# Differential and latent attention layer with a gated feed-forward block

A Trainium2 kernel in Tile, and a series of changes to it. Each change is traced through the code, then its result is given.

The kernel normalises and projects 592 tokens, runs eight differential and eight latent attention heads, mixes them through `w_out`, and applies a gated feed-forward block. Most fp32 matmul operands are split into an F32R high part and a low part, and `mm3` forms products in three matmul passes that accumulate in PSUM. In the attention phase the pools `pj`, `pss`, `pst` and `pso` hold 4, 2, 1 and 1 of the eight PSUM banks. Python generators run as streams: `Streams.run` picks the lowest-ranked ready one, and `take` and `give` decide when a stream may issue work for a bank. `keep_in_program_order` pins PE in that phase, and V, S and Q from `e.ordered = True` until `e.ordered = False`, to the order of issue, while Tile adds the semaphores and slot waits.

## The inputs

The reference program's inputs, by name, type and shape:

~~~text
x_prompt: float32 [1, 512, 2048]
x_sample: float32 [1, 64, 2048]
cache_diff_k: float32 [1, 1, 128, 8, 2, 64]
cache_diff_v: float32 [1, 1, 128, 8, 128]
cache_mla_ckv: float32 [1, 1, 128, 256]
cache_mla_krope: float32 [1, 1, 128, 64]
meta_tokens: float32 [16, 2048]
rel_bias: float32 [32, 8]
norm_attn_g: float32 [1, 2048]
w_in: float32 [1, 2048, 3904]
diff_lambda: float32 [1, 4, 64]
diff_subln_g: float32 [1, 128]
mla_q_norm_g: float32 [1, 512]
mla_w_uq: float32 [1, 512, 1536]
mla_kv_norm_g: float32 [1, 256]
mla_w_ukv: float32 [1, 256, 2048]
w_out: float32 [1, 2048, 2048]
norm_ffn_g: float32 [1, 2048]
ffn_w_gate: float32 [1, 2048, 5632]
ffn_w_up: float32 [1, 2048, 5632]
ffn_w_down: float32 [1, 5632, 2048]
final_norm_g: float32 [2048]
~~~

## The kernel

This version passes the check below. Parts that the changes do not touch are left out, as marked.

~~~python
import itertools
import math
from contextlib import ExitStack
import numpy as np
import concourse.bass as bass
import concourse.tile as tile
from concourse import mybir
from concourse._compat import with_exitstack
F32 = mybir.dt.float32
F32R = mybir.dt.float32r
AF = mybir.ActivationFunctionType
ALU = mybir.AluOpType
AX = mybir.AxisListType
PSUM = bass.MemoryType.PSUM
DRAM = bass.MemoryType.DRAM
P = 128
D = 2048
KC = D // P
SEQ, NM, NS, PAST = 512, 16, 64, 128
OWN = NS + NM
TQ = SEQ + NS
T = NM + TQ
TH = T // 2
TP = T + PAST
QH = TQ // 2
TPH = TP // 2
H = 8
DH = 64
QL, KVL = 512, 256
FF = 5632
FC = FF // P
EPS = 1e-6
LAM_INIT = 0.8 - 0.6 * math.exp(-0.3 * 0)
MLA_SCALE = (128 + 64) ** -0.5
BIG = 2.0**100
NREL = 656
OFF_K, OFF_V, OFF_CQ, OFF_CKV, OFF_KR = 1024, 2048, 3072, 3584, 3840
WR_BUFS, WH_BUFS, Z_BUFS, OT_BUFS = 2, 2, 3, 4
HELD = 2
class Streams:
    def __init__(self):
        self.now = 0.0
        self.live = []
        self.slots = {}
    def bank(self, name, bufs):
        self.slots[name] = [0.0] * bufs
    def take(self, name):
        free = self.slots[name]
        while not free or free[0] > self.now:
            yield max(free[0] - self.now, 0.01) if free else 0.1
        free.pop(0)
    def give(self, name, delay):
        self.slots[name].append(self.now + delay)
        self.slots[name].sort()
    def spawn(self, rank, gen, after=()):
        e = dict(rank=rank, gen=gen, ready=self.now, after=list(after), done=False)
        self.live.append(e)
        return e
    def run(self):
        while self.live:
            free = [e for e in self.live if all(a["done"] for a in e["after"])]
            ready = [e for e in free if e["ready"] <= self.now]
            if not ready:
                self.now = min(e["ready"] for e in free)
                continue
            e = min(ready, key=lambda e: e["rank"])
            try:
                y = next(e["gen"])
            except StopIteration:
                e["done"] = True
                self.live.remove(e)
                continue
            if isinstance(y, list):
                e["after"] = y
            else:
                e["after"], e["ready"] = [], self.now + y
class OrderedTensorEngine:
    def __init__(self, tc, streams):
        self.tc, self.streams, self.pe = tc, streams, tc.nc.tensor
    def matmul(self, out, lhsT, rhs, start, stop):
        n = int(np.prod(rhs.shape[1:]))
        self.streams.now += max(n, 256) * (0.00042 if rhs.dtype == F32R else 0.00168)
        self.tc.keep_in_program_order(self.pe.matmul(out, lhsT, rhs, start=start, stop=stop))
    def transpose(self, out, in_, identity):
        self.streams.now += 0.11
        self.tc.keep_in_program_order(self.pe.transpose(out, in_, identity))
class Engine:
    def __init__(self, tc, engine):
        self.tc, self.engine, self.ordered = tc, engine, False
    def __getattr__(self, name):
        issue = getattr(self.engine, name)
        def call(*args, **kwargs):
            ins = issue(*args, **kwargs)
            return self.tc.keep_in_program_order(ins) if self.ordered else ins
# ... lines 95 to 103 left out
):
    nc = tc.nc
    V, S, Q, G = Engine(tc, nc.vector), Engine(tc, nc.scalar), Engine(tc, nc.sync), nc.gpsimd
    st = Streams()
    PE = OrderedTensorEngine(tc, st)
    cp = ctx.enter_context(tc.tile_pool(name="cp", bufs=1))
    dp = ctx.enter_context(tc.tile_pool(name="dp", bufs=1, space=DRAM))
    wp_cm = tc.tile_pool(name="wp", bufs=2)
    wp = wp_cm.__enter__()
    S.preload_act_table_set("natural_log_exp_and_others")
    def load(dst, src):
        Q.dma_start(dst, src)
    def store(dst, src):
        Q.dma_start(dst, src)
    def const(name, shape, src):
        t = cp.tile(shape, F32, name=name)
        load(t, src)
        return t
    ident = const("ident", [P, P], c_ident)
    def f32(ap):
        return ap.bitcast(F32)
    def sub_lo(lo, src, hi):
        V.tensor_tensor(lo, src, f32(hi), op=ALU.subtract)
    def split(hi, lo, src):
        S.activation(hi, src, AF.Copy)
        sub_lo(lo, src, hi)
    def split_scaled(hi, lo, src, g):
        S.activation(hi, src, AF.Copy, scale=g)
        V.scalar_tensor_tensor(lo, src, g, f32(hi), op0=ALU.mult, op1=ALU.subtract)
# ... lines 133 to 138 left out
    def weights(src, kcs, cols, pool=None):
        pool = pool or wp
        wr = pool.tile([P, kcs, cols], F32, name="wr", tag="wr", bufs=WR_BUFS)
        load(wr, src)
        wh = pool.tile([P, kcs, cols], F32R, name="wh", tag="wh", bufs=WH_BUFS)
        wl = pool.tile([P, kcs, cols], F32R, name="wl", tag="wl", bufs=WH_BUFS)
        split(wh, wl, wr)
        return wh, wl
    def mm3(outs, wh, wl, xh, xl, start, stop):
        n = len(outs)
        for p, (w, x) in enumerate(((wh, xh), (wh, xl), (wl, xh))):
            for i in range(n):
                PE.matmul(outs[i], w, x[i], start=start and p == 0, stop=stop and p == 2)
    def halves(ap):
        n = ap.shape[1] // 2
        return [ap[:, 0:n], ap[:, n:2 * n]]
    def project(ps, wsrc, xs):
        n = xs[0][0].shape[1] // 2
        for hf in range(2):
            wh, wl = weights(
                wsrc[hf * 8 * P:(hf + 1) * 8 * P, :].rearrange("(k p) c -> p k c", p=P), 8, P)
            for k in range(8):
                kc = hf * 8 + k
                mm3([ps[:, 0, 0:n], ps[:, 1, 0:n]], wh[:, k, :], wl[:, k, :],
                    halves(xs[kc][0]), halves(xs[kc][1]), kc == 0, kc == KC - 1)
                yield 0
    def project_stacked(ps, wsrc, xs):
        n = xs[0][0].shape[1] // 2
        for hf in range(2):
            wr = wp.tile([P, 8, P], F32, name="wr", tag="wr", bufs=WR_BUFS)[:, :, 0:DH]
            load(wr, wsrc[hf * 8 * P:(hf + 1) * 8 * P, :].rearrange("(k p) c -> p k c", p=P))
            w = wp.tile([P, 8, P], F32R, name="wh", tag="wh", bufs=WH_BUFS)
            split(w[:, :, 0:DH], w[:, :, DH:P], wr)
            for k in range(8):
                kc = hf * 8 + k
                for j, x in enumerate(xs[kc]):
                    for i, xi in enumerate(halves(x)):
                        PE.matmul(ps[:, i, 0:n], w[:, k, :], xi, start=kc + j == 0, stop=kc + j == KC)
                yield 0
    def probabilities_times_values(pt_b, p5, vkeys, vpast, pool, tbanks, pso, pace, done):
        def evac(name, src, rows, cols):
            hi = pool.tile([P, cols], F32R, name=name + "h", tag="pkh", bufs=3)
            lo = pool.tile([P, cols], F32R, name=name + "l", tag="pkl", bufs=3)
            split(hi[0:rows], lo[0:rows], src[0:rows, 0:cols])
            return hi, lo
        def times_values(n, p, c0):
            rows = p[0].shape[0]
            vh, vl = (v[0:rows] for v in vkeys[n])
            ph, pl = p
            for m, (a, b) in enumerate(((vh, ph), (vh, pl), (vl, ph))):
                PE.matmul(po[:, c0:c0 + ph.shape[1]], a, b, start=(n == 0 and m == 0), stop=(n == 3 and m == 2))
        def cut(pair, rows, c0, c1):
            return tuple(t[0:rows, c0:c1] for t in pair)
        yield from st.take("po")
        po = pso.tile([P, 512], F32, name="po", tag="po")
        last = []
        for g, blocks in enumerate((((0, 0), (0, 1), (0, 2), (0, 3)), ((1, 0), (1, 1), (1, 2), (1, 3)),
# ... lines 196 to 209 left out
            if g == 3:
                own = [pool.tile([P, NS], F32R, name="p5" + x) for x in "hl"]
# ... lines 212 to 228 left out
        po5 = pso.tile([P, 512], F32, name="po", tag="po")
        n = 0
        for (vh, vl), (ph, pl) in ((vpast, cut(pair, P, 256, 256 + NS)),
                                   ([v[0:OWN] for v in vkeys[4]], cut(own, OWN, 0, NS))):
            for a, b in ((vh, ph), (vh, pl), (vl, ph)):
                PE.matmul(po5[:, 0:NS], a, b, start=(n == 0), stop=(n == 5))
                n += 1
        done(po5[:, 0:NS], SEQ, TQ)
        st.give("po", 1.0)
    def scores(b, sp, passes):
        if b == 4:
            n, W, q0, k0 = NS, P + NS, SEQ, T - NS
        else:
            n, W, q0, k0 = P, 144 + P * b, P * b, 0
        flat = W <= 512
        pieces = [(0, W, k0)] if flat else [(0, W // 2, 0), (1, W // 2, W // 2)]
        for bank, w, k0 in pieces:
            for i, (q, k) in enumerate(passes):
                PE.matmul(sp[0:n, bank, 0:w], q[:, q0:q0 + n], k[:, k0:k0 + w],
                          start=i == 0, stop=i == len(passes) - 1)
        if flat:
            return n, W, sp[0:n, 0, 0:W], lambda t: t
        return n, W, sp[0:n, :, 0:W // 2], lambda t: t.rearrange("p (a b) -> p a b", a=2)
    def ev(ps, n=TH):
        return ps[:, :, 0:n]
    def hv(t, n=T):
        return t[:, 0:n].rearrange("p (a b) -> p a b", a=2)
    PSUMS = {}
    def sum_squares(bank, tiles, tile_of):
        n = tiles[0].shape[1]
        total = None
# ... lines 260 to 273 left out
    xspill = dp.tile([KC, P, TQ], F32, name="xspill")
    x1spill = dp.tile([KC, P, TQ], F32, name="x1spill")
    x2spill = dp.tile([KC, P, TQ], F32, name="x2spill")
    actspill = dp.tile([FC, P, TQ], F32, name="actspill")
    sumspill = dp.tile([FC // 2, P, 4, QH], F32, name="sumspill")
    partspill = dp.tile([FC // 2, P, 8, 2, QH], F32, name="partspill")
    mspill = [dp.tile([P, TQ], F32, name=f"mspill{h}") for h in range(KC)]
    kmask = dp.tile([P, TP], F32, name="kmask")
    qmask = dp.tile([P, TQ], F32, name="qmask")
    trow = dp.tile([H, NREL], F32, name="trow")
    tsk = dp.tile([H, P, NREL], F32, name="tsk")
    def skewed(h, first, rows, cols):
        return bass.AP(tsk.tensor, tsk.offset + h * P * NREL + first, [[NREL - 1, rows], [1, cols]])
    with ExitStack() as ph:
        xp = ph.enter_context(tc.tile_pool(name="xp", bufs=1))
        az = ph.enter_context(tc.tile_pool(name="az", bufs=1))
        pj = ph.enter_context(tc.tile_pool(name="pj", bufs=2, space=PSUM))
        pss = ph.enter_context(tc.tile_pool(name="pss", bufs=1, space=PSUM))
        pst = ph.enter_context(tc.tile_pool(name="pst", bufs=1, space=PSUM))
        pso = ph.enter_context(tc.tile_pool(name="pso", bufs=1, space=PSUM))
        def pjt():
            return pj.tile([P, 2, 512], F32, name="ps", tag="ps")
        def sbig(name="sp"):
            return pss.tile([P, 2, 512], F32, name=name, tag="sp")
        PSUMS.update(ps=pjt, sp=sbig)
        def tbank(name="tp"):
            return pst.tile([P, 512], F32, name=name, tag="tp")
        def ztile(name="z"):
            return az.tile([P, T], F32, name=name, tag="z", bufs=Z_BUFS)
        def x_room(k, w, name, dtype=F32R):
            return xp.tile([P, T], dtype, name=name, tag=f"x{w}{k}")
        LATE = ((9, "h"), (13, "h"), (13, "l"), (15, "h"), (15, "l"), (12, "h"), (12, "l"), (14, "h"), (14, "l"),
# ... lines 306 to 309 left out
        xh, xl = [[x[k, w] for k in range(KC)] for w in "hl"]
        xs1 = list(zip(xh, xl))
        xsq = [(a[:, NM:T], b[:, NM:T]) for a, b in xs1]
        rb = az.tile([P, T], F32, name="rb", tag="rb")
        lamv = az.tile([P, 2], F32, name="lamv")
        ones = cp.tile([P, P], F32, name="ones")
        V.memset(ones, 1.0)
        tok = [(P * j, P) for j in range(4)] + [(SEQ, OWN)]
        ptr = pjt()
        psq, psk, psv = pjt(), pjt(), None
        for e in (V, S, Q):
            e.ordered = True
        with tc.tile_pool(name="xn", bufs=1) as xn, tc.tile_pool(name="xc", bufs=1, side="right") as xc:
            gains = xn.tile([P, P], F32, name="gains")
            V.memset(gains, 0.0)
            rows = 0
            for g in (g_attn, g_ffn, g_fin, g_q, g_kv, g_sub):
                n = g.shape[0] // P
                load(gains[rows:rows + n, :], g.rearrange("(c p) -> c p", p=P))
                rows += n
            oh = xc.tile([32, NREL], F32, name="oh")
            load(oh, c_onehot)
            rbt = xc.tile([32, H], F32, name="rbt")
            load(rbt, rel_bias)
            ssp = az.tile([P, 5, 4], F32, name="ssp")
            V.memset(ssp, 1.0)
            junk = xn.tile([P, 512], F32, name="junk")
            xt_in = {}
            def load_x(cg):
                cs = slice(cg * 512, (cg + 1) * 512)
                for j, (o, n) in enumerate(tok):
                    t = xn.tile([P, 512], F32, name="xn", tag=f"xn{j}", bufs=4)
                    if j == 0:
                        load(t[0:NM, :], meta[:, cs])
                        load(t[NM:P, :], x_prompt[0:P - NM, cs])
                    elif j == 4:
                        load(t[0:NM, :], x_prompt[SEQ - NM:SEQ, cs])
                        load(t[NM:OWN, :], x_sample[:, cs])
                    else:
                        load(t, x_prompt[o - NM:o - NM + n, cs])
                    xt_in[cg, j] = t
            def transpose_x(kc):
                cg, k = kc // 4, kc % 4
                if kc % 2 == 0:
                    both = sbig("pxt").rearrange("p a b -> p (a b)")
                    parts = [(both[:, 0:T], slice(0, T))]
                    outs = [both[:, o:o + n] for o, n in tok]
                else:
                    main, rest = tbank("pxa"), pso.tile([P, 512], F32, name="pxb", tag="po")
                    parts = [(main, slice(0, SEQ)), (rest[:, 0:OWN], slice(SEQ, T))]
                    outs = [main[:, o:o + n] for o, n in tok[:4]] + [rest[:, 0:OWN]]
                for j, (o, n) in enumerate(tok):
                    PE.transpose(outs[j], xt_in[cg, j][0:n, k * P:(k + 1) * P], ident[0:n, 0:n])
                xt = xn.tile([P, T], F32, name="xt", tag="xt", bufs=7)
                g = gA[:, kc:kc + 1]
                for src, c in parts:
                    split_scaled(xh[kc][:, c], xl[kc][:, c], src, g)
                    V.tensor_copy(xt[:, c], src)
                store(xspill[kc], xt[:, NM:T])
            def squares(cg, js):
                for j in js:
                    n = tok[j][1]
                    S.activation(junk[0:n], xt_in[cg, j][0:n], AF.Square, accum_out=ssp[0:n, j, cg:cg + 1])
            def raw_weights(pool, r0, c0):
                wr = pool.tile([P, 8, P], F32, name="wr", tag="wr", bufs=WR_BUFS)
                load(wr, w_in[r0:r0 + 8 * P, c0:c0 + P].rearrange("(k p) c -> p k c", p=P))
                return wr
            def split_raw(pool, wr):
                wh = pool.tile([P, 8, P], F32R, name="wh", tag="wh", bufs=WH_BUFS)
                wl = pool.tile([P, 8, P], F32R, name="wl", tag="wl", bufs=WH_BUFS)
                split(wh, wl, wr)
                return wh, wl
            load_x(0)
            raws = [raw_weights(wp, 0, 0), raw_weights(xn, 0, OFF_K)]
            load_x(1)
            raws += [raw_weights(wp, 8 * P, 0), raw_weights(xn, 8 * P, OFF_K)]
            load_x(2)
            load_x(3)
            lamt = xc.tile([P, 4, DH], F32, name="lamt")
            load(lamt, lam_p.rearrange("a b -> (a b)").unsqueeze(0).to_broadcast([P, 4 * DH]).rearrange(
                "p (a b) -> p a b", a=4))
            pg = tbank("pg")
            PE.transpose(pg[:, 0:P], gains, ident)
            gT = cp.tile([P, rows], F32, name="gT")
            V.tensor_copy(gT, pg[:, 0:rows])
            gA, gF, gE, gq, gkv, g08 = (gT[:, a:b] for a, b in ((0, 16), (16, 32), (32, 48), (48, 52), (52, 54), (54, 55)))
            trs = xc.tile([H, NREL], F32, name="trs")
            for i, (a, b) in enumerate(((0, 512), (512, NREL))):
                PE.matmul(ptr[0:H, i, 0:b - a], rbt, oh[:, a:b], start=True, stop=True)
                V.tensor_copy(trs[:, a:b], ptr[0:H, i, 0:b - a])
            squares(0, range(5))
            transpose_x(0)
            ws = [split_raw(wp, raws[0])]
            transpose_x(1)
            ws.append(split_raw(xn, raws[1]))
            for kc in range(KC):
                if kc:
                    if kc + 1 < KC:
                        transpose_x(kc + 1)
                if kc > 3:
                    squares(kc // 4, ((), (0,), (1, 2), (3, 4))[kc % 4])
                if kc in (2, 5):
                    raws.append(raw_weights(wp, kc // 5 * 8 * P, OFF_V))
                if kc in (4, 6):
                    ws.append(split_raw((wp, xn)[kc // 2 - 2], raws[kc // 2]))
                elif kc == 8:
                    store(trow, trs)
                elif kc == 10:
                    ws.append(split_raw(wp, raws[4]))
                for i, ps in enumerate((psq, psk)):
# ... lines 420 to 423 left out
            psv = sbig("psv")
            def first_values(hf):
                wh, wl = ws[4 + hf]
                for k in range(8):
# ... lines 428 to 430 left out
            ss = az.tile([P, 5], F32, name="ss")
            rc = az.tile([P, 5], F32, name="rc")
# ... lines 433 to 437 left out
            pb = [tbank("prb"), pso.tile([P, 512], F32, name="prb", tag="po")]
# ... lines 439 to 444 left out
            lprod = xc.tile([P, 2, DH], F32, name="lprod")
            lsum = xc.tile([P, 2], F32, name="lsum")
# ... lines 447 to 459 left out
        ap_cm = tc.tile_pool(name="ap", bufs=1, reuse_waits="tile")
        ap = ap_cm.__enter__()
        both = [slice(0, DH), slice(DH, P)]
        kv = ph.enter_context(tc.tile_pool(name="kv", bufs=1, side="right", reuse_waits="tile"))
        zl = ph.enter_context(tc.tile_pool(name="zl", bufs=1, side="right", reuse_waits="tile"))
        zk_cm = tc.tile_pool(name="zk", bufs=1, side="right", reuse_waits="tile")
        zk = zk_cm.__enter__()
        def keys_room(tag, name):
            return kv.tile([P, TP], F32R, name=name, tag=tag, bufs=2)
        def values_room(tag, name, dtype=F32R):
            return kv.tile([P, 6, P], dtype, name=name, tag=tag, bufs=2)
        qs = [[[zl.tile([P, TQ], F32R, name=f"q{i}{c}{s}", tag=f"q{i}{c}{s}") for s in "sz"] for c in range(2)]
              for i in range(2)]
        for i in range(2):
            for c in range(2):
                G.memset(f32(qs[i][c][1][both[1 - c], :]), 0.0)
        pt_b = [ap.tile([P, P * (b + 2)], F32, name=f"p{b}") for b in range(4)]
        for b in range(4):
            G.memset(pt_b[b][:, NM + P * (b + 1):P * (b + 2)], 0.0)
        p5 = ap.tile([NS, OWN + P], F32, name="p5")
        G.memset(p5[:, 0:NM], 0.0)
        def natural(src32, dst_p, dst_s, keep):
            yield from st.take("tp")
            pa = tbank("pna")
            for j in range(4):
                PE.transpose(pa[:, j * P:(j + 1) * P], src32[:, j * P:(j + 1) * P], ident)
            na = ap.tile([P, 4, P], F32, name="na", tag="na")
            V.tensor_copy(na, pa.rearrange("p (j c) -> p j c", j=4))
            store(dst_p[0:SEQ, :].rearrange("(j p) c -> p j c", p=P), na)
            st.give("tp", 1.9)
            yield 1.0
            yield from st.take("tp")
            pb = tbank("pnb")
            PE.transpose(pb[0:OWN, 0:P], src32[:, SEQ:T], ident)
            nb = ap.tile([OWN, P], F32, name="nb", tag="nb")
            S.activation(nb, pb[0:OWN, 0:P], AF.Copy)
            store(dst_p[SEQ:SEQ + NM, :], nb[0:NM, :])
            store(dst_s, nb[NM:OWN, :])
            keep(na, nb)
            st.give("tp", 1.5)
        def split_keys(khs, kl, c0, src):
            n = src.shape[1]
            for c, kh in enumerate(khs):
# ... lines 503 to 505 left out
        def keys(h, z, khs, kl):
            c = slice(h * P, (h + 1) * P)
            ck = ap.tile([P, P], F32, name="ck", tag="ck", bufs=2)
# ... lines 509 to 517 left out
        def values(h, z, vh, vl):
            c = slice(h * P, (h + 1) * P)
            cv = ap.tile([P, P], F32, name="cv", tag="ck", bufs=2)
            load(cv, cache_v[:, c])
            split(vh[:, 5, :], vl[:, 5, :], cv)
            yield 1.2
            def keep(na, nb):
                split(vh[:, 0:4, :], vl[:, 0:4, :], na)
                split(vh[0:OWN, 4, :], vl[0:OWN, 4, :], nb)
            yield from natural(z, nv_p[:, c], nv_s[:, c], keep)
            yield 1.5
        def diff_attend(h, khs, kl, vh, vl):
            bias = ap.tile([P, 528], F32, name="bias")
            load(bias, skewed(h, 127, P, 528))
            G.memset(bias[0:64, 464:528], -BIG)
            bias5 = ap.tile([NS, P + NS], F32, name="bias5")
            load(bias5[:, 0:NS], skewed(h, 527, NS, NS))
            load(bias5[:, NS:NS + P], skewed(h, 399, NS, P))
            yield 3.0
            for b in range(5):
                ls = ap.tile([P, 2], F32, name="ls", tag="ls", bufs=4)
                es = []
                for c in range(2):
                    yield from st.take("sp")
                    n, W, view, vw = scores(b, sbig(), list(zip(qs[h % 2][c], (khs[c], kl))))
                    nm = ap.tile([P, 1], F32, name="nm", tag="nm", bufs=4)
                    e = ap.tile([P, 528], F32, name="e", tag="e", bufs=3)
                    bt = bias5 if b == 4 else bias[:, 528 - W:528]
                    V.tensor_tensor_reduce(
                        out=vw(e[0:n, 0:W]), in0=view, in1=vw(bt), op0=ALU.add, op1=ALU.min,
                        scale=-1.0, scalar=3e38, accum_out=nm[0:n])
                    S.activation(e[0:n, 0:W], e[0:n, 0:W], AF.Exp, bias=nm[0:n], scale=-1.0,
                                 accum_out=ls[0:n, c:c + 1])
                    es.append(e)
                    st.give("sp", 1.2 + 0.0015 * W)
                    if c == 0:
                        yield 1.2 + 0.0015 * W
                V.reciprocal(ls[0:n], ls[0:n])
                V.tensor_tensor(ls[0:n], ls[0:n], lamv[0:n], op=ALU.mult)
                V.tensor_scalar(es[1][0:n, 0:W], es[1][0:n, 0:W], ls[0:n, 1:2], None, op0=ALU.mult)
                dst = p5[:, NM:NM + W] if b == 4 else pt_b[b][:, 0:W]
                V.scalar_tensor_tensor(dst, es[0][0:n, 0:W], ls[0:n, 0:1], es[1][0:n, 0:W],
                                       op0=ALU.mult, op1=ALU.subtract)
                yield 1.2 + 0.0015 * W
            scored[h]["done"] = True
            yield 2.5
            o32 = ap.tile([P, TQ], F32, name="o32")
            yield from probabilities_times_values(
                pt_b, p5, [(vh[:, t, :], vl[:, t, :]) for t in range(5)],
                (vh[:, 5, :], vl[:, 5, :]), ap, [("tp", tbank)], pso, 1.0,
                lambda po, lo_, hi_: S.activation(o32[:, lo_:hi_], po, AF.Copy))
            sq = ap.tile([P, TQ], F32, name="sq")
            S.activation(sq, o32, AF.Square)
            yield 3.5
            yield from st.take("sp")
            pq = sbig("pq")
            for i in range(2):
                PE.matmul(pq[:, i, 0:QH], ones, sq[:, i * QH:(i + 1) * QH], start=True, stop=True)
            V.tensor_scalar(hv(sq, TQ), ev(pq, QH), 1.0 / P, EPS, op0=ALU.mult, op1=ALU.add)
            r = ap.tile([P, TQ], F32, name="r")
            rsqrt(r, sq)
            V.scalar_tensor_tensor(o32, o32, g08, r, op0=ALU.mult, op1=ALU.mult)
            if h < H - 1:
                store(mspill[h], o32)
            else:
                yield [released[h]]
                mix_rooms(h)
                split(mixh[h], mixl[h], o32)
            st.give("sp", 1.7)
            yield 2.0
        def key_latent_norm():
            pq = yield from sum_squares("sp", zs[4:6], ztile)
            v = ztile("v")
            V.tensor_scalar(hv(v), ev(pq), 1.0 / KVL, EPS, op0=ALU.mult, op1=ALU.add)
            st.give("sp", 1.5)
            r = ztile("r")
            rsqrt(r, v)
            for i in range(2):
                V.scalar_tensor_tensor(zs[4 + i], zs[4 + i], gkv[:, i:i + 1], r, op0=ALU.mult, op1=ALU.mult)
            yield 8.0
            for j in range(5):
                o, n = tok[j]
                yield from st.take("tp")
                pn = tbank("pn")
                for i in range(2):
                    PE.transpose(pn[0:n, i * P:(i + 1) * P], zs[4 + i][:, o:o + n], ident)
                nn = ap.tile([P, 4, P], F32, name="nn", tag="na").rearrange("p a b -> p (a b)")
                V.tensor_copy(nn[0:n, 0:KVL], pn[0:n, 0:KVL])
                r = min(n, NM + SEQ - o)
                store(nckv_p[o:o + r, :], nn[0:r, 0:KVL])
                if j == 4:
                    store(nckv_s, nn[NM:OWN, 0:KVL])
                st.give("tp", 1.5)
                yield 3.0
        zs = [None] * 7
        nat = [None] * 16
        att = [None] * H
        scored = [dict(done=False) for _ in range(H)]
        def projections():
            for h in range(H):
                ps = psq if h == 0 else pjt()
                if h:
                    yield from project(ps, w_in[:, h * P:(h + 1) * P], xsq)
                if h >= 2:
                    yield [scored[h - 2]]
                z = ztile()[:, 0:TQ]
                V.scalar_tensor_tensor(hv(z, TQ), ev(ps, QH), DH ** -0.5, hv(rb[:, NM:T], TQ),
                                       op0=ALU.mult, op1=ALU.mult)
                for c in range(2):
# ... lines 627 to 650 left out
                if h == H - 1:
                    st.spawn(2, latent_keys(), [scored[H - 1], att[H - 2]])
                vh, vl = values_room("vh", "vh"), values_room("vl", "vl")
                nat[2 * h + 1] = st.spawn(0, values(h, z, vh, vl))
                att[h] = st.spawn(1, diff_attend(h, khs, kl, vh, vl),
                                  [nat[2 * h], nat[2 * h + 1]] + ([att[h - 1]] if h else []))
            for i in (4, 5, 6, 0, 1):
                off = OFF_CQ + i * P
                ps = pjt()
                if i == 6:
                    yield from project_stacked(ps, w_in[:, OFF_KR:OFF_KR + DH], xs1)
                else:
                    yield from project(ps, w_in[:, off:off + P], xs1 if i > 3 else xsq)
                if i > 3:
                    zs[i] = zk.tile([P, T], F32, name=f"zl{i}")
                if i == 6:
                    t = ztile()
                    S.activation(hv(t[both[0], :]), ev(ps[both[1]]), AF.Copy)
                    V.tensor_tensor(hv(t[both[0], :]), hv(t[both[0], :]), ev(ps[both[0]]), op=ALU.add)
                    for r in both:
                        V.tensor_tensor(zs[i][r, :], t[both[0], :], rb[both[0], :], op=ALU.mult)
                elif i > 3:
                    V.tensor_tensor(hv(zs[i]), ev(ps), hv(rb), op=ALU.mult)
                    if i == 5:
                        key_norm.append(st.spawn(2, key_latent_norm()))
                else:
                    yield [scored[H - 2]]
                    query_latent(i, query_columns(ps))
            off = OFF_CQ + 2 * P
            ps = [pjt(), pjt()]
            for g in range(4):
                wh, wl = weights(w_in[g * 4 * P:(g + 1) * 4 * P, off:off + 2 * P].rearrange(
                    "(k p) c -> p k c", p=P), 4, 2 * P)
                if g == 3:
# ... lines 685 to 704 left out
        normed, key_norm = [], []
        def query_columns(ps):
            z = ztile()[:, 0:TQ]
            V.tensor_tensor(hv(z, TQ), ev(ps, QH), hv(rb[:, NM:T], TQ), op=ALU.mult)
            return z
        def query_latent(i, z):
            cqh[i], cql[i] = (zl.tile([P, TQ], F32R, name=f"cq{w}{i}", tag=f"q{i // 2}{i % 2}{t}")
                              for w, t in zip("hl", "sz"))
            if i == 0:
                sqs[0] = values_room("vl", "sqs", F32).rearrange("p a b -> p (a b)")[:, 0:TQ]
                S.activation(sqs[0], z, AF.Square)
            else:
                sq = ztile("sq")[:, 0:TQ] if i == 3 else ap.tile([P, TQ], F32, name="sq")
                S.activation(sq, z, AF.Square)
                G.tensor_tensor(sqs[0], sqs[0], sq, op=ALU.add)
            split_scaled(cqh[i], cql[i], z, gq[:, i:i + 1])
# ... lines 721 to 723 left out
        def mix_rooms(h):
            mixh[h], mixl[h] = (x_room(h, w, f"mx{w}{h}")[:, 0:TQ] for w in "hl")
# ... lines 726 to 769 left out
        sign = az.tile([P, 1], F32, name="sign")
        load(sign, c_rot)
        rk, ch, cl, rq = [], [], [], []
        def latent_keys():
# ... lines 774 to 779 left out
            cache = ap.tile([P, 4, P], F32, name="cache", tag="na")
# ... lines 781 to 812 left out
            nn = ap.tile([P, 4, P], F32, name="nn", tag="na").rearrange("p a b -> p (a b)")
# ... lines 814 to 824 left out
        def latent_room():
# ... lines 826 to 828 left out
            aq.append(ph.enter_context(tc.tile_pool(name="aq", bufs=1, side="right", reuse_waits="tile")))
            for i in range(2):
                pb = [aq[0].tile([P, P * (b + 2)], F32, name=f"p{b}{i}") for b in range(4)]
                for b in range(4):
                    G.memset(pb[b][:, NM + P * (b + 1):P * (b + 2)], 0.0)
                p5 = aq[0].tile([NS, OWN + P], F32, name=f"p5{i}")
# ... lines 835 to 838 left out
            km_rooms.append(aq[0].tile([P, TP], F32R, name="km3"))
            kw.append(aq[0].tile([P, 4, P], F32R, name="kw"))
            named["done"] = True
        km_rooms, kw = [], []
        def mix_out(first_out):
            for i in range(KC):
# ... lines 845 to 859 left out
                x = (aq[0] if i % 2 else az).tile([P, T], F32, name="xo", tag="xo" if i % 2 else "rb")[:, 0:TQ]
# ... lines 861 to 880 left out
        turns = itertools.cycle(((9, "l"), (11, "h")))
        def weights4(src, shape, whole=True):
            n = int(np.prod(shape[1:]))
            def tile_at(k, w, dtype):
# ... lines 885 to 907 left out
        def pair_values(j):
            wh, wl = weights4(w_ukv4[:, :, 2 * j:2 * j + 2, 128:256], [P, 2, 2, P])
            vh = aq[0].tile([P, 6, 2 * P], F32R, name="vh")
            vl = aq[0].tile([P, 6, 2 * P], F32R, name="vl")
            for i, (o, n) in enumerate(tok + [(T, PAST)]):
                yield from st.take("tp")
                pv = tbank("pv")
                for k in range(2):
                    mm3([pv[0:n, 0:256]], ch[k][:, o:o + n], cl[k][:, o:o + n],
                        [wh[:, k]], [wl[:, k]], k == 0, k == 1)
                split(vh[0:n, i, :], vl[0:n, i, :], pv[0:n, 0:256])
                st.give("tp", 1.6)
                yield 0.5
            valued[j].update(done=True, v=(vh, vl))
# ... lines 922 to 940 left out
        def latent_attend(h, qn, km):
# ... lines 942 to 944 left out
            for b in range(5):
# ... lines 946 to 949 left out
                nm = aq[0].tile([P, 1], F32, name="nm", tag="nm", bufs=4)
                ls = aq[0].tile([P, 1], F32, name="ls", tag="ls", bufs=4)
                e = aq[0].tile([P, 528], F32, name="e", tag="e", bufs=2)
# ... lines 953 to 974 left out
        def heads():
            yield 4.5
            for j in range(H // 2):
                zr = yield from rotary_queries(j)
                for i in range(2):
# ... lines 980 to 985 left out
                    qk = yield from queries_keys(h)
                    lat[h] = st.spawn(h, latent_attend(h, *qk), [asked[h - 1]] if h else [])
                    yield 0.5
                if j:
                    yield [lat[2 * j - 1]]
                yield from pair_values(j)
            prepared["done"] = True
        for name, n in (("ps", 0), ("sp", 0), ("tp", 1), ("po", 1)):
            st.bank(name, n)
        st.spawn(9, projections())
        st.run()
    PE = nc.tensor
    wp_cm.__exit__(None, None, None)
    def pool(name, side="left"):
        cm = tc.tile_pool(name=name, bufs=1, side=side, reuse_waits="tile")
        return cm.__enter__(), lambda: cm.__exit__(None, None, None)
    bc, close_bc = pool("bc", "right")
    rw, close_rw = pool("rw")
    sq2 = rw.tile([P, TQ], F32, name="sq2", tag="rows", bufs=2)
    rb2 = rw.tile([P, TQ], F32, name="rb2", tag="rows", bufs=2)
    operands = {}
    ORDER = (1, 2, 4, 5, 6, 3, 7)
    CHAIN = ((1, "a"), (5, "b"), (6, "a"), (2, "c"), (7, "a"), (3, "b"), (4, "a"))
    WIDE = ((1, "a"), (2, "c"), (4, "d"), (5, "b"), (6, "a"), (3, "b"), (7, "a"))
    def pin(ins):
        if pinned[0]:
            tc.keep_in_program_order(ins)
    pinned = [False]
    def operand_tile(m, p):
        b = bc.tile([P, 2, QH], F32R, name=f"b{p}_{m}")
        operands[m, p] = (b[:, 0, :], b[:, 1, :])
        return b
# ... lines 1018 to 1022 left out
    def quarters(b1, b2):
        return b1[:, 0:QH], b1[:, QH:TQ], b2[:, 0:QH], b2[:, QH:TQ]
# ... lines 1025 to 1034 left out
    def load_raw(pool, src, r0, nk, c0, bufs, tag="raw"):
        r = pool.tile([P, nk, 256], F32, name="raw", tag=tag, bufs=bufs)
        load(r, src[r0:r0 + nk * P, c0:c0 + 256].rearrange("(k p) c -> p k c", p=P))
        return r
    pm = ctx.enter_context(tc.tile_pool(name="pm", bufs=8, space=PSUM, reuse_waits="tile"))
    def pmt():
        return pm.tile([P, 512], F32, name="m", tag="m")
    spare = []
    def weight_tiles(wpool, n):
        if n == 8 or not spare:
            both = [wpool.tile([P, 8, P], F32R, name=x, tag=x, bufs=2) for x in ("wh", "wl")]
# ... lines 1046 to 1050 left out
    def winograd(wpool, spool, raws, slots, take, banks=None, engine=V, step=lambda: None, stag=("ws", 3),
# ... lines 1052 to 1061 left out
        def subtotal(n, engine, op, xs, ys):
            w = spool.tile([P, n, P], F32, name="ws", tag=stag[0], bufs=stag[1])
# ... lines 1064 to 1105 left out
    for tag, cols, bufs in (("x", TQ, 3), ("xg", TQ, 2), ("bs", QH, 4), ("wr", 4 * P, WR_BUFS),
                            ("wh", 4 * P, WH_BUFS), ("wl", 4 * P, WH_BUFS)):
        ma.tile([P, cols], F32, name=tag, tag=tag, bufs=bufs)
    mx, close_mx = pool("mx")
    mixed = [[mx.tile([P, TQ], F32R, name=f"m{w}{h}") for w in "hl"] for h in reversed(range(H))][::-1]
    mixh, mixl = [m[0] for m in mixed], [m[1] for m in mixed]
    for m in range(8):
        for p in ORDER:
            bc.tile([P, 2, QH], F32, name=f"b{p}_{m}")
    ws = {}
    def last_room(p):
        return bc.tile([P, 2, QH], F32, name=f"b{p}_7")
    last_rooms = {p: last_room(p) for p in ORDER[:6]}
    making = iter(())
    def fetch(n):
        if n < 2 * KC:
            i, r0 = n // 2, 1024 + n % 2 * 512
            src = w_out[r0:r0 + 512, i * P:(i + 1) * P].rearrange("(k p) c -> p k c", p=P)
            if n < 2:
                wr, wh, wl = (bc.tile([P, 2, QH], t, name=f"b{p}_5").rearrange("p a b -> p (a b)")[
# ... lines 1126 to 1148 left out
    for i in range(KC):
        x = ma.tile([P, TQ], F32, name="x", tag="x", bufs=3)
# ... lines 1151 to 1169 left out
        if m % 2:
            xg = ma.tile([P, TQ], F32, name="xg", tag="xg", bufs=2)
# ... lines 1172 to 1174 left out
        if i % 2:
            if m < 7:
                sums = [last_rooms[p][:, m % 2, :] for p in (5, 6, 4, 3)]
            else:
                sums = [ma.tile([P, QH], F32, name="bs", tag="bs", bufs=4) for _ in range(4)]
# ... lines 1180 to 1198 left out
    def combined(c11, c12, c21, c22, chain):
# ... lines 1200 to 1210 left out
        def take(p, banks):
            if p == 1:
                room = fb.tile([P, 2, QH], F32, name="s", tag="parts", bufs=2)
                s.update({1: room[:, 0, :], 2: room[:, 1, :]})
                S.activation(s[1], banks[1], AF.Copy)
            elif p == 6:
                V.tensor_tensor(s[2], s[1], banks[6], op=ALU.add)
                V.tensor_tensor(c12, s[2], banks[5], op=ALU.add)
            elif p == 3:
                V.tensor_tensor(c12, c12, banks[3], op=ALU.add)
            elif p == 7:
                V.tensor_tensor(s[2], s[2], banks[7], op=ALU.add)
                V.tensor_tensor(c22, s[2], banks[5], op=ALU.add)
                V.tensor_tensor(c21, s[2], banks[4], op=ALU.add)
            elif p == 2:
                V.tensor_tensor(c11, s[1], banks[2], op=ALU.add)
        return take
    PIECE = {1: 0, 2: 2, 3: 3, 5: 4, 6: 5, 4: 6, 7: 7}
    def fetch_parts(m, p):
        load(f32(operand_tile(m % 8, p)), partspill[m, :, PIECE[p]])
# ... lines 1231 to 1243 left out
    def fetch_whole(m, p, src):
        operand_tile(m % 8, p)
        load(f32(operands[m % 8, p][1]), src)
    def act_quarter(m, q):
        return actspill[2 * m + q // 2, :, q % 2 * QH:(q % 2 + 1) * QH]
    def starter():
        def whole(m, p):
            q = PIECE[p]
            return act_quarter(m, q) if q < 4 else sumspill[m, :, q - 4]
# ... lines 1253 to 1287 left out
    WHOLE = 2
    def parts(u, srcs):
        for p in ORDER:
            b = fb.tile([P, 2, QH], F32R, name="parts", tag="parts", bufs=2)
# ... lines 1292 to 1297 left out
    def fetch_raw(m0, n, d):
        fetched[m0, d] = [load_raw(fr, w_down, m0 * 256, 2 * n, d * 256, 2)]
    def fetch_raw_in_halves(m0, n, d):
        fetched[m0, d] = []
        for i, tag in enumerate(("cg", "cu")):
            r = fb.tile([P, 2, TQ], F32, name="raw", tag=tag, bufs=2)
# ... lines 1304 to 1308 left out
    def accumulator(i, tile):
        y[i] = halves(tile)
        load(tile, x2spill[i])
# ... lines 1312 to 1315 left out
    for u in range(FC // 2):
        out = {}
        for which, wsrc in (("g", w_gate), ("u", w_up)):
# ... lines 1319 to 1325 left out
            c = fb.tile([P, 2, TQ], F32, name="c", tag="c" + which, bufs=2)
# ... lines 1327 to 1329 left out
            if ending:
# ... lines 1331 to 1333 left out
                accumulator(0, rw.tile([P, TQ], F32, name="y0", tag="rows", bufs=2))
                combine, w, g = take, quarters(c[:, 0, :], c[:, 1, :]), out["g"]
                g = quarters(g[:, 0, :], g[:, 1, :])
                def take(p, banks):
                    combine(p, banks)
                    if p in (2, 7, 3, 4):
                        q = {2: 0, 3: 1, 4: 2, 7: 3}[p]
                        G.tensor_tensor(w[q], w[q], g[q], op=ALU.mult)
# ... lines 1342 to 1344 left out
            def step():
# ... lines 1346 to 1354 left out
                if ending:
                    next(start)
                    if done[0] == 2:
                        accumulator(1, rw.tile([P, TQ], F32, name="y1", tag="rows", bufs=2))
# ... lines 1359 to 1389 left out
    y234 = rw.tile([P, 8 * 256], F32, name="y234", tag="raw", bufs=1)
# ... lines 1391 to 1414 left out
        def take(p, banks):
            for c in parts[p]:
                V.tensor_tensor(c, c, banks[p], op=ALU.add)
# ... lines 1418 to 1420 left out
    def room(names, dtype=F32):
        return bc.tile([P, 2, QH], dtype, name=next(names)).rearrange("p a b -> p (a b)")
    def squares(i, h):
        alone = i == 0 or h and i > KC - 4
        t, c = room(names if alone else sums)[:, 0:QH], y[i][h]
        if h or i % 2 == 0:
            S.activation(t, c, AF.Square)
        else:
            G.tensor_tensor(t, c, c, op=ALU.mult)
        S.activation(c, c, AF.Copy, scale=gE[:, i:i + 1])
        if alone:
            sqs[h].append(t)
        else:
            G.tensor_tensor(sqs[h][0], sqs[h][0], t, op=ALU.add)
# ... lines 1435 to 1474 left out
    for bi, n in enumerate(blocks):
        slots = [(first + k) % 8 for k in range(n)]
        if bi + 1 < len(blocks):
# ... lines 1478 to 1481 left out
            def step():
                next(build, None)
            for d in range(KC // 2):
# ... lines 1485 to 1489 left out
                elif bi == 0 and d == 2:
# ... lines 1491 to 1493 left out
                    y[5] = [yy.tile([P, QH], F32, name="y5"), y5]
# ... lines 1495 to 1497 left out
                if bi == 0 and d > 1:
                    for i in range(2 * d + 2, min(2 * d + 4, KC)):
                        accumulator(i, yy.tile([P, TQ], F32, name=f"y{i}"))
# ... lines 1501 to 1531 left out
BUCKET_STARTS = (8, 12, 16, 23, 32, 46, 64, 91)
def bucket(rel):
    n = abs(rel)
    b = n if n < 8 else 7 + sum(n >= s for s in BUCKET_STARTS)
    return b + (16 if rel > 0 else 0)
def shape_constants():
# ... lines 1538 to 1543 left out
    ang = pos[None, :] * np.tile(inv.astype(np.float32), 4)[:, None]
# ... lines 1545 to 1555 left out
_INS = {
# ... lines 1557 to 1562 left out
_OUTS = [
# ... lines 1564 to 1569 left out
_CONSTS = ["onehot", "cos", "sin", "rot", "ident", "kmask", "qmask"]
def kernel(**inputs):
# ... lines 1572 to 1575 left out
    def add(name, a):
        arrays[name] = a
        args.append(nc.dram_tensor(name, a.shape, mybir.dt.from_np(a.dtype), kind="ExternalInput").ap())
# ... lines 1579 to 1582 left out
    for i, (shape, _) in enumerate(_OUTS):
        args.append(nc.dram_tensor(f"out_{i}", shape, F32, kind="ExternalOutput").ap())
# ... lines 1585 to 1589 left out
~~~

## The check

Each version is built for the chip and then run in the instruction-level simulator with its race detector on. The run must end, and the outputs must be finite and agree with the reference within bounds. A version can fail by a data race (a PSUM bank conflict among them), a semaphore race, a deadlock, NaN or inf, wrong values, a read of memory that it has not written, or a refusal by the build. The simulator fills memory that was never written with NaN and refuses most reads of bytes that still belong to an earlier tile. Tile gives a tile its slot at its first write; tiles of one tag take their slots in the order in which the code first writes them, while other ready work may be reordered; a deadlock over slots is found when the kernel is built.

## Change 1, to the kernel above

This one passes the check and is taken as given; a later change starts from it.

~~~diff
--- before.py
+++ after.py
@@ -235,7 +235,7 @@
                 n += 1
         done(po5[:, 0:NS], SEQ, TQ)
         st.give("po", 1.0)
-    def scores(b, sp, passes):
+    def scores(b, sp, passes, bank=0):
         if b == 4:
             n, W, q0, k0 = NS, P + NS, SEQ, T - NS
         else:
~~~

## Change 2, to the kernel above

This one passes the check and is taken as given; a later change starts from it.

~~~diff
--- before.py
+++ after.py
@@ -487,6 +487,7 @@
             V.tensor_copy(na, pa.rearrange("p (j c) -> p j c", j=4))
             store(dst_p[0:SEQ, :].rearrange("(j p) c -> p j c", p=P), na)
             st.give("tp", 1.9)
+            st.give("na", 5.5)
             yield 1.0
             yield from st.take("tp")
             pb = tbank("pnb")
@@ -990,7 +991,7 @@
                     yield [lat[2 * j - 1]]
                 yield from pair_values(j)
             prepared["done"] = True
-        for name, n in (("ps", 0), ("sp", 0), ("tp", 1), ("po", 1)):
+        for name, n in (("ps", 0), ("sp", 0), ("tp", 1), ("po", 1), ("na", 1)):
             st.bank(name, n)
         st.spawn(9, projections())
         st.run()
~~~

## Change 3, on top of change 2

~~~diff
--- before.py
+++ after.py
@@ -110,16 +110,11 @@
     dp = ctx.enter_context(tc.tile_pool(name="dp", bufs=1, space=DRAM))
     wp_cm = tc.tile_pool(name="wp", bufs=2)
     wp = wp_cm.__enter__()
-    S.preload_act_table_set("natural_log_exp_and_others")
     def load(dst, src):
         Q.dma_start(dst, src)
     def store(dst, src):
         Q.dma_start(dst, src)
-    def const(name, shape, src):
-        t = cp.tile(shape, F32, name=name)
-        load(t, src)
-        return t
-    ident = const("ident", [P, P], c_ident)
+    ident = cp.tile([P, P], F32, name="ident")
     def f32(ap):
         return ap.bitcast(F32)
     def sub_lo(lo, src, hi):
@@ -315,7 +310,6 @@
         ones = cp.tile([P, P], F32, name="ones")
         V.memset(ones, 1.0)
         tok = [(P * j, P) for j in range(4)] + [(SEQ, OWN)]
-        ptr = pjt()
         psq, psk, psv = pjt(), pjt(), None
         for e in (V, S, Q):
             e.ordered = True
@@ -325,20 +319,25 @@
             rows = 0
             for g in (g_attn, g_ffn, g_fin, g_q, g_kv, g_sub):
                 n = g.shape[0] // P
-                load(gains[rows:rows + n, :], g.rearrange("(c p) -> c p", p=P))
+                S.dma_start(gains[rows:rows + n, :], g.rearrange("(c p) -> c p", p=P))
                 rows += n
+                if g is g_attn:
+                    S.dma_start(ident, c_ident)
             oh = xc.tile([32, NREL], F32, name="oh")
-            load(oh, c_onehot)
+            S.dma_start(oh, c_onehot)
             rbt = xc.tile([32, H], F32, name="rbt")
-            load(rbt, rel_bias)
+            S.dma_start(rbt, rel_bias)
+            S.preload_act_table_set("natural_log_exp_and_others")
             ssp = az.tile([P, 5, 4], F32, name="ssp")
             V.memset(ssp, 1.0)
             junk = xn.tile([P, 512], F32, name="junk")
             xt_in = {}
-            def load_x(cg):
-                cs = slice(cg * 512, (cg + 1) * 512)
+            def load_x(cg, c0=0, c1=512):
+                cs = slice(cg * 512 + c0, cg * 512 + c1)
                 for j, (o, n) in enumerate(tok):
-                    t = xn.tile([P, 512], F32, name="xn", tag=f"xn{j}", bufs=4)
+                    if c0 == 0:
+                        xt_in[cg, j] = xn.tile([P, 512], F32, name="xn", tag=f"xn{j}", bufs=4)
+                    t = xt_in[cg, j][:, c0:c1]
                     if j == 0:
                         load(t[0:NM, :], meta[:, cs])
                         load(t[NM:P, :], x_prompt[0:P - NM, cs])
@@ -347,7 +346,6 @@
                         load(t[NM:OWN, :], x_sample[:, cs])
                     else:
                         load(t, x_prompt[o - NM:o - NM + n, cs])
-                    xt_in[cg, j] = t
             def transpose_x(kc):
                 cg, k = kc // 4, kc % 4
                 if kc % 2 == 0:
@@ -379,8 +377,17 @@
                 wl = pool.tile([P, 8, P], F32R, name="wl", tag="wl", bufs=WH_BUFS)
                 split(wh, wl, wr)
                 return wh, wl
-            load_x(0)
-            raws = [raw_weights(wp, 0, 0), raw_weights(xn, 0, OFF_K)]
+            def first_weights(hf):
+                for i, c0 in enumerate((0, OFF_K)):
+                    if not hf:
+                        raws.append((wp, xn)[i].tile([P, 8, P], F32, name="wr", tag="wr", bufs=WR_BUFS))
+                    load(raws[i][:, 4 * hf:4 * hf + 4, :], w_in[4 * hf * P:4 * (hf + 1) * P, c0:c0 + P].rearrange(
+                        "(k p) c -> p k c", p=P))
+            raws, ws = [], []
+            load_x(0, 0, 256)
+            first_weights(0)
+            load_x(0, 256, 512)
+            first_weights(1)
             load_x(1)
             raws += [raw_weights(wp, 8 * P, 0), raw_weights(xn, 8 * P, OFF_K)]
             load_x(2)
@@ -394,20 +401,28 @@
             V.tensor_copy(gT, pg[:, 0:rows])
             gA, gF, gE, gq, gkv, g08 = (gT[:, a:b] for a, b in ((0, 16), (16, 32), (32, 48), (48, 52), (52, 54), (54, 55)))
             trs = xc.tile([H, NREL], F32, name="trs")
-            for i, (a, b) in enumerate(((0, 512), (512, NREL))):
-                PE.matmul(ptr[0:H, i, 0:b - a], rbt, oh[:, a:b], start=True, stop=True)
-                V.tensor_copy(trs[:, a:b], ptr[0:H, i, 0:b - a])
-            squares(0, range(5))
+            def relative_biases():
+                for i, (a, b) in enumerate(((0, 512), (512, NREL))):
+                    ptr = tbank("ptr")
+                    PE.matmul(ptr[0:H, 0:b - a], rbt, oh[:, a:b], start=True, stop=True)
+                    V.tensor_copy(trs[:, a:b], ptr[0:H, 0:b - a])
+            def split_first(i, hf):
+                if not hf:
+                    ws.append([(wp, xn)[i].tile([P, 8, P], F32R, name=x, tag=x, bufs=WH_BUFS) for x in ("wh", "wl")])
+                c = slice(4 * hf, 4 * hf + 4)
+                split(ws[i][0][:, c, :], ws[i][1][:, c, :], raws[i][:, c, :])
             transpose_x(0)
-            ws = [split_raw(wp, raws[0])]
+            split_first(0, 0)
+            split_first(1, 0)
             transpose_x(1)
-            ws.append(split_raw(xn, raws[1]))
             for kc in range(KC):
-                if kc:
-                    if kc + 1 < KC:
-                        transpose_x(kc + 1)
-                if kc > 3:
-                    squares(kc // 4, ((), (0,), (1, 2), (3, 4))[kc % 4])
+                if kc and kc + 1 < KC:
+                    transpose_x(kc + 1)
+                if kc in (1, 2):
+                    split_first(kc - 1, 1)
+                if kc == 3:
+                    relative_biases()
+                squares(kc // 4, ((), (0,), (1, 2), (3, 4))[kc % 4])
                 if kc in (2, 5):
                     raws.append(raw_weights(wp, kc // 5 * 8 * P, OFF_V))
                 if kc in (4, 6):
@@ -479,6 +494,7 @@
         p5 = ap.tile([NS, OWN + P], F32, name="p5")
         G.memset(p5[:, 0:NM], 0.0)
         def natural(src32, dst_p, dst_s, keep):
+            yield from st.take("na")
             yield from st.take("tp")
             pa = tbank("pna")
             for j in range(4):
~~~

The change moves small constant loads to the scalar queue, loads and splits the first inputs and weights in halves, defers `squares` and the relative biases, and makes `natural` take `"na"`. Two things are to be checked: whether each part of `xt_in`, `raws` and `ws` is written before its first reader, and whether every `st.take("na")` is met by a `give` that no waiting stream holds back.

`load_x(0, 0, 256)` creates `xt_in[0, j]` and `load_x(0, 256, 512)` fills its other columns, both ahead of `transpose_x(0)`. `first_weights(0)` and `first_weights(1)` fill chunks 0 to 3 and 4 to 7 of `raws[0]` and `raws[1]` before any split. The first halves of `ws[0]` and `ws[1]` are split before the loop and the second halves at `kc` 1 and 2, while chunk 4 comes up at `kc` 4. `raws[4]`, the third `wr` tile of `wp`, is loaded at `kc` 2, after `raws[0]` was last read at `kc` 1. Each part is written before its reader.

The two `pj` slots go to `psq` and `psk`. `ptr` now uses the `tp` bank, and `V.tensor_copy` empties each `ptr` before the next write.

Slot `"na"` starts with one entry. `natural` takes it, then waits only for `"tp"`, and gives it back before its next wait. It asks for `"na"` first, so no `natural` holds `"tp"` while waiting for `"na"`. Each call takes one and gives one, so every take is served.

Verdict: it passes the check.

Result: the version passed the check.

## Change 4, on top of change 3

~~~diff
--- before.py
+++ after.py
@@ -114,7 +114,11 @@
         Q.dma_start(dst, src)
     def store(dst, src):
         Q.dma_start(dst, src)
-    ident = cp.tile([P, P], F32, name="ident")
+    def const(name, shape, src):
+        t = cp.tile(shape, F32, name=name)
+        load(t, src)
+        return t
+    ident = const("ident", [P, P], c_ident)
     def f32(ap):
         return ap.bitcast(F32)
     def sub_lo(lo, src, hi):
~~~

The change restores the `const` helper and loads `ident` through `Q` where it is created, while the later `S.dma_start(ident, c_ident)` stays. Two things are to be checked: whether the two DMA writes of `ident` are ordered against each other and against every `PE.transpose` that reads it, and whether the earlier first write gives `ident` a slot in `cp` that no other tile's bytes share.

`const` issues `Q.dma_start` into `ident`, and further down `S.dma_start(ident, c_ident)` writes the same 128 by 128 tile. The first reader, `PE.transpose(pg[:, 0:P], gains, ident)`, comes after both in the code. The Trainium skill's page "DMA: Bandwidth & Descriptors" says that queues do not order two DMAs; a wait on the first one's completion does. Tile records the write after a write on `ident` and supplies that wait, and each transpose depends on the second write in the same way.

The wait on S always ends. Nothing earlier touches `ident`, and `Q.ordered` is still False there, so the first DMA has no predecessor. Both copies carry `c_ident`, so the bytes agree.

`cp` is entered through `ctx` with `bufs=1`, and there a tile's tag is its name. `ident`, `ones` and `gT` therefore have separate slots. The earlier write only claims the `ident` slot sooner, and no second tile of that tag queues for it. The transposes read a complete identity.

Verdict: it passes the check.

Result: the version passed the check.

## Change 5, on top of change 1

~~~diff
--- before.py
+++ after.py
@@ -536,20 +536,27 @@
             yield 3.0
             for b in range(5):
                 ls = ap.tile([P, 2], F32, name="ls", tag="ls", bufs=4)
-                es = []
+                es, flat = [], b != 3
+                asked = []
                 for c in range(2):
-                    yield from st.take("sp")
-                    n, W, view, vw = scores(b, sbig(), list(zip(qs[h % 2][c], (khs[c], kl))))
-                    nm = ap.tile([P, 1], F32, name="nm", tag="nm", bufs=4)
-                    e = ap.tile([P, 528], F32, name="e", tag="e", bufs=3)
-                    bt = bias5 if b == 4 else bias[:, 528 - W:528]
-                    V.tensor_tensor_reduce(
-                        out=vw(e[0:n, 0:W]), in0=view, in1=vw(bt), op0=ALU.add, op1=ALU.min,
-                        scale=-1.0, scalar=3e38, accum_out=nm[0:n])
-                    S.activation(e[0:n, 0:W], e[0:n, 0:W], AF.Exp, bias=nm[0:n], scale=-1.0,
-                                 accum_out=ls[0:n, c:c + 1])
-                    es.append(e)
-                    st.give("sp", 1.2 + 0.0015 * W)
+                    if not (c and flat):
+                        yield from st.take("sp")
+                        sp = sbig()
+                    asked.append(scores(b, sp, list(zip(qs[h % 2][c], (khs[c], kl))), c))
+                    if flat and not c:
+                        continue
+                    for c in range(2) if flat else (c,):
+                        n, W, view, vw = asked[c]
+                        nm = ap.tile([P, 1], F32, name="nm", tag="nm", bufs=4)
+                        e = ap.tile([P, 528], F32, name="e", tag="e", bufs=3)
+                        bt = bias5 if b == 4 else bias[:, 528 - W:528]
+                        V.tensor_tensor_reduce(
+                            out=vw(e[0:n, 0:W]), in0=view, in1=vw(bt), op0=ALU.add, op1=ALU.min,
+                            scale=-1.0, scalar=3e38, accum_out=nm[0:n])
+                        S.activation(e[0:n, 0:W], e[0:n, 0:W], AF.Exp, bias=nm[0:n], scale=-1.0,
+                                     accum_out=ls[0:n, c:c + 1])
+                        es.append(e)
+                    st.give("sp", 1.3 + 0.0025 * W if flat else 1.2 + 0.0015 * W)
                     if c == 0:
                         yield 1.2 + 0.0015 * W
                 V.reciprocal(ls[0:n], ls[0:n])
@@ -558,7 +565,7 @@
                 dst = p5[:, NM:NM + W] if b == 4 else pt_b[b][:, 0:W]
                 V.scalar_tensor_tensor(dst, es[0][0:n, 0:W], ls[0:n, 0:1], es[1][0:n, 0:W],
                                        op0=ALU.mult, op1=ALU.subtract)
-                yield 1.2 + 0.0015 * W
+                yield 1.8 + 0.002 * W if flat else 1.2 + 0.0015 * W
             scored[h]["done"] = True
             yield 2.5
             o32 = ap.tile([P, TQ], F32, name="o32")
@@ -613,8 +620,32 @@
         nat = [None] * 16
         att = [None] * H
         scored = [dict(done=False) for _ in range(H)]
+        def latent_tile(i):
+            off = OFF_CQ + i * P
+            ps = pjt()
+            if i == 6:
+                yield from project_stacked(ps, w_in[:, OFF_KR:OFF_KR + DH], xs1)
+            else:
+                yield from project(ps, w_in[:, off:off + P], xs1 if i > 3 else xsq)
+            if i > 3:
+                zs[i] = zk.tile([P, T], F32, name=f"zl{i}")
+            if i == 6:
+                t = ztile()
+                S.activation(hv(t[both[0], :]), ev(ps[both[1]]), AF.Copy)
+                V.tensor_tensor(hv(t[both[0], :]), hv(t[both[0], :]), ev(ps[both[0]]), op=ALU.add)
+                for r in both:
+                    V.tensor_tensor(zs[i][r, :], t[both[0], :], rb[both[0], :], op=ALU.mult)
+            elif i > 3:
+                V.tensor_tensor(hv(zs[i]), ev(ps), hv(rb), op=ALU.mult)
+                if i == 5:
+                    key_norm.append(st.spawn(2, key_latent_norm()))
+            else:
+                yield [scored[H - 2]]
+                query_latent(i, query_columns(ps))
         def projections():
             for h in range(H):
+                if h == 4:
+                    yield from latent_tile(4)
                 ps = psq if h == 0 else pjt()
                 if h:
                     yield from project(ps, w_in[:, h * P:(h + 1) * P], xsq)
@@ -654,28 +685,8 @@
                 nat[2 * h + 1] = st.spawn(0, values(h, z, vh, vl))
                 att[h] = st.spawn(1, diff_attend(h, khs, kl, vh, vl),
                                   [nat[2 * h], nat[2 * h + 1]] + ([att[h - 1]] if h else []))
-            for i in (4, 5, 6, 0, 1):
-                off = OFF_CQ + i * P
-                ps = pjt()
-                if i == 6:
-                    yield from project_stacked(ps, w_in[:, OFF_KR:OFF_KR + DH], xs1)
-                else:
-                    yield from project(ps, w_in[:, off:off + P], xs1 if i > 3 else xsq)
-                if i > 3:
-                    zs[i] = zk.tile([P, T], F32, name=f"zl{i}")
-                if i == 6:
-                    t = ztile()
-                    S.activation(hv(t[both[0], :]), ev(ps[both[1]]), AF.Copy)
-                    V.tensor_tensor(hv(t[both[0], :]), hv(t[both[0], :]), ev(ps[both[0]]), op=ALU.add)
-                    for r in both:
-                        V.tensor_tensor(zs[i][r, :], t[both[0], :], rb[both[0], :], op=ALU.mult)
-                elif i > 3:
-                    V.tensor_tensor(hv(zs[i]), ev(ps), hv(rb), op=ALU.mult)
-                    if i == 5:
-                        key_norm.append(st.spawn(2, key_latent_norm()))
-                else:
-                    yield [scored[H - 2]]
-                    query_latent(i, query_columns(ps))
+            for i in (5, 6, 0, 1):
+                yield from latent_tile(i)
             off = OFF_CQ + 2 * P
             ps = [pjt(), pjt()]
             for g in range(4):
~~~

The change has `diff_attend` issue both maps' scores into one `sp` tile for every block except `b == 3`, passing `c` as `bank`, and moves latent tile 4 ahead of head 4 through `latent_tile`. Two things are to be checked: whether each map's scores stay intact in `sp` until its `tensor_tensor_reduce` reads them, and whether `latent_tile(4)` gets its `pj`, `wp` and `zk` slots without waiting on later-issued work.

`scores` receives `c` as `bank`, but `pieces = [(0, W, k0)]` for a flat block and `for bank, w, k0 in pieces` rebinds the name to 0. The matmuls write `sp[0:n, 0, 0:w]`, and the function returns `sp[0:n, 0, 0:W]`. Blocks 0, 1, 2 and 4 are flat, with `W` of 144, 272, 400 and 192.

For such a block `if flat and not c: continue` postpones the read of map 0. Map 1's first matmul then has `start=True` on the same columns of the same tile, which overwrites map 0 in PSUM. Only then do both `V.tensor_tensor_reduce` calls run, and `asked[0]` and `asked[1]` name one view. PE order and Tile's waits make this free of races, yet `es[0]` and `es[1]` both hold map 1.

`latent_tile(4)` is harmless: it reads its `pj` tile before returning, and `zl4` has its own tag. In `pt_b[0]` to `pt_b[2]` and `p5`, however, map 0 is lost, so `o32` and the tokens built from it carry wrong values.

Verdict: it gives wrong values.

Result: the version gave wrong values.

~~~text
output 0 (1, 512, 2048): relative error 1.131e+00 (under 2e-2 is asked for); farthest at (0, 308, 226): 23.472946166992188 for -27.225008010864258
output 1 (1, 64, 2048): relative error 8.271e-01 (under 2e-2 is asked for); farthest at (0, 0, 1595): -14.00145149230957 for 13.644608497619629
output 2 (1, 1, 528, 8, 2, 64): relative error 8.359e-07 (under 2e-2 is asked for); farthest at (0, 0, 408, 5, 1, 13): -12.200701713562012 for -12.200729370117188
output 3 (1, 1, 528, 8, 128): relative error 8.350e-07 (under 2e-2 is asked for); farthest at (0, 0, 496, 1, 79): 12.56949234008789 for 12.569520950317383
output 4 (1, 1, 528, 256): relative error 8.283e-07 (under 2e-2 is asked for); farthest at (0, 0, 84, 251): -12.199614524841309 for -12.199590682983398
[cut]
~~~
